# A change to a kernel

A Trainium2 kernel in Tile. Each change is traced through the code before it is run; then its result is given, and at the end why.

## The inputs

From the reference program:

~~~python
D_MODEL = 1024
BATCH = 1
SEQ = 256
DEPTH = 2
N_MIXERS = 2
N_HEADS = 16
HEAD_DIM = D_MODEL // N_HEADS
MOBA_BLOCK = 256
MOBA_TOPK = 3
Q_CHUNK = 32
ROPE_THETA = 10000.0
CONV_WIDTH = 3
D_FF = 2816
RMS_EPS = 1e-6
NEG_INF = -1e30
N_CONV_LAYERS = (DEPTH + 1) // 2
N_ATTN_LAYERS = DEPTH // 2
kernel_name = "hybrid_shortconv_moba_convffn"
_drawn_inputs = setup_inputs
def setup_inputs(seed: int = 0) -> dict:
    key = jax.random.key(seed)
    ks = jax.random.split(key, 16)
    D = D_MODEL
    f32 = jnp.float32
    def nrm(k, shape, scale):
        return jax.random.normal(k, shape, dtype=f32) * scale
    return {
        "x": nrm(ks[0], (BATCH, SEQ, D), 1.0),
        "mix_norm": 1.0 + nrm(ks[1], (DEPTH, D), 0.02),
        "sc_w_in": nrm(ks[2], (N_CONV_LAYERS, D, 3 * D), D ** -0.5),
        "sc_w_conv": nrm(ks[3], (N_CONV_LAYERS, CONV_WIDTH, D), CONV_WIDTH ** -0.5),
        "sc_w_out": nrm(ks[4], (N_CONV_LAYERS, D, D), D ** -0.5),
        "moba_w_qkv": nrm(ks[5], (N_ATTN_LAYERS, D, 3 * D), D ** -0.5),
        "moba_w_o": nrm(ks[6], (N_ATTN_LAYERS, D, D), D ** -0.5),
        "ffn_norm": 1.0 + nrm(ks[7], (DEPTH, D), 0.02),
        "ffn_w_up": nrm(ks[8], (DEPTH, D, 2 * D_FF), D ** -0.5),
        "ffn_w_conv": nrm(ks[9], (DEPTH, CONV_WIDTH, 2 * D_FF), CONV_WIDTH ** -0.5),
        "ffn_w_down": nrm(ks[10], (DEPTH, D_FF, D), D_FF ** -0.5),
        "final_norm": 1.0 + nrm(ks[11], (D,), 0.02),
    }
def setup_inputs(seed=0):
    import zlib
    import numpy as np
    out = dict(_drawn_inputs(seed))
    spreads = {}
    factors = {'ffn_norm': 3.469, 'final_norm': 2.827}
    for name, (base, spread) in spreads.items():
        noise = np.random.default_rng([zlib.crc32(name.encode()), seed]).standard_normal(out[name].shape)
        drawn = base * np.exp(spread * noise) if base else spread * noise
        out[name] = __import__('jax').numpy.asarray(drawn.astype(out[name].dtype))
    for name, factor in factors.items():
        out[name] = (out[name] * factor).astype(out[name].dtype)
    return out
~~~

## The kernel

This version passes the check below.

~~~python
from contextlib import ExitStack
from functools import partial
import numpy as np
import concourse.bass as bass
import concourse.tile as tile
from concourse import mybir
from concourse._compat import with_exitstack
F32 = mybir.dt.float32
F32R = mybir.dt.float32r
AF = mybir.ActivationFunctionType
ALU = mybir.AluOpType
P = 128
D = 1024
T = 256
DFF = 2816
NH = 16
HD = 64
ND = D // P
NF = DFF // P
EPS = 1e-6
NEG = -1e30
U = 1024
LAG_MIX = 3
LAG_FFN = 4
NG = 4
GROUPS = 4
LOADS = 4
SPLITS = 6
NBIG = 14
NT = 10
LINE = 128
INPUTS_AT = {0: 0, "out": 0, 1: 0, "down0": 0, 2: 0, "o": 0, 3: 0, "down1": 0}
NPS = 7
def in_turn(w):
    return w.reshape(*w.shape[:-1], -1, 2).swapaxes(-1, -2).reshape(w.shape)
WARM = 7
FIRST = [(0, ((0, 0),)), (0, ((0, 1), (0, 2)))]
FIRST += [(k, tuple((j, i) for i in range(3))) for k, j in ((0, 1), (1, 0), (1, 1))]
FIRST += [(k, tuple((j, i) for j in range(2) for i in range(3))) for k in range(2, ND)]
def weight_plan():
    plan = [("first", n) for n in range(len(FIRST))]
    for j in range(ND):
        if j > 1:
            plan += [("in", 0, 1, j), ("in", 0, 2, j), ("in", 0, 0, j)]
        if j >= LAG_MIX:
            plan.append(("out", 0, j - LAG_MIX))
    plan += [("out", 0, j) for j in range(ND - LAG_MIX, ND)]
    for layer in range(2):
        if layer == 1:
            for g in range(GROUPS):
                plan += [(n, g, half) for n in "qk" for half in range(2)]
                if g in (0, GROUPS - 1):
                    plan += [("v", g // 2, c) for c in range(4)]
            plan += [("o", m) for m in range(ND)]
        for j in range(NF):
            plan += [("up", layer, 0, j), ("up", layer, 1, j)]
            if j >= LAG_FFN:
                plan.append(("down", layer, j - LAG_FFN))
        plan += [("down", layer, j) for j in range(NF - LAG_FFN, NF)]
    return plan
PLAN = weight_plan()
INDEX = {k: i for i, k in enumerate(PLAN)}
NU = len(PLAN)
def weights_at(u, part):
    n = PLAN[u]
    if n[0] == "v" or n[:2] == ("down", 1):
        return 64
    if n[0] == "up" and n[1] == 1 and n[3] > LAG_FFN:
        return 16 if part == "lo" else 48
    second = {"first": n[1] % 2, "in": n[2:3] == (2,), "out": True, "down": False, "up": n[2:3] == (1,)}
    return 16 if second.get(n[0], n[-1] % 2) else 48
WIDTH = [P * len(FIRST[k[1]][1]) if k[0] == "first" else U for k in PLAN]
CHUNKS = [[0, 1, 2, 3, 4], [5, 6], [7, 8], [9, 10]]
while CHUNKS[-1][-1] + 1 < NU:
    _s = CHUNKS[-1][-1] + 1
    CHUNKS.append(list(range(_s, min(_s + 2, NU))))
CHUNK_OF = {u: (c, sum(WIDTH[v] for v in us if v < u)) for c, us in enumerate(CHUNKS) for u in us}
CHUNK_WIDTH = [sum(WIDTH[u] for u in us) for us in CHUNKS]
CHUNK_START = [P * sum(CHUNK_WIDTH[:c]) for c in range(len(CHUNKS))]
class InOrder:
    def __init__(self, tc, engine):
        self.tc, self.engine, self.last = tc, engine, None
    def __getattr__(self, name):
        f = getattr(self.engine, name)
        def call(*args, **kw):
            r = f(*args, **kw)
            if self.last is not None:
                self.tc.add_manual_dep(
                    r.ins,
                    self.last.name,
                    mybir.DependencyInfo(
                        mybir.DependencyClass.NoSync, mybir.DependencyReason.DATA
                    ),
                    reason="issue order",
                )
            self.last = r.ins
            return r
        return call
@with_exitstack
def trunk(ctx: ExitStack, tc: tile.TileContext, x, wall, small, ropes, masks, final, out):
    nc = tc.nc
    V, S, G, E, Q = (
        InOrder(tc, e) for e in (nc.vector, nc.scalar, nc.gpsimd, nc.tensor, nc.sync)
    )
    cp = ctx.enter_context(tc.tile_pool(name="cp", bufs=1))
    wp = ctx.enter_context(tc.tile_pool(name="wp", bufs=LOADS))
    ap_ = ctx.enter_context(tc.tile_pool(name="act", bufs=2))
    pp = ctx.enter_context(tc.tile_pool(name="pp", bufs=4, space=bass.MemoryType.PSUM))
    head = cp.tile([P, NG * ND + 2 * T], F32, name="head")
    gn_c = head[:, : NG * ND]
    xt = [head[:, NG * ND :].rearrange("p (a t) -> p a t", a=2)]
    xt += [cp.tile([P, 2, T], F32, name=f"xt{i}") for i in range(1, 4)]
    sm = cp.tile([P, 3 * ND + 2 * 3 * 2 * NF], F32, name="sm")
    rope = cp.tile([P, 3, T], F32, name="rope")
    mk = cp.tile([P, P + T], F32, name="mk")
    ones = cp.tile([P, P], F32, name="ones")
    eps = cp.tile([P, 80], F32, name="eps")[:, 0:1]
    ones_r = cp.tile([P, P + 80], F32R, name="ones_r")[:, :P]
    def line(pool, w, off=0, dtype=F32, **kw):
        return pool.tile([P, -(-(off + w) // LINE) * LINE], dtype, **kw)[:, off : off + w]
    class Turned:
        def __init__(self, places):
            self.columns = places.rearrange("p a i -> p i a")
            self.places = places
    def by_place(v):
        return v.rearrange("p (i a) -> p a i", a=2)
    def turned(**kw):
        return Turned(ap_.tile([P, T], F32R, **kw).rearrange("p (a i) -> p a i", a=2))
    def gain(i, m):
        return gn_c[:, i * ND + m : i * ND + m + 1]
    def mix_tap(t, j):
        o = t * ND + j
        return sm[:, o : o + 1]
    def ffn_tap(layer, t, half, j):
        o = 3 * ND + ((layer * 3 + t) * 2 + half) * NF + j
        return sm[:, o : o + 1]
    state = {"dma": 0, "split": 0}
    raw, hi, lo = {}, {}, {}
    def load_chunk(queue=None):
        c = state["dma"]
        state["dma"] += 1
        w = CHUNK_WIDTH[c]
        raw[c] = wp.tile([P, w], F32, name=f"raw{c}", tag="raw", bufs=LOADS)
        if queue is None:
            load_part(Q, c, 0, w)
    def load_part(queue, c, a, b):
        s = CHUNK_START[c]
        src = wall[s : s + P * CHUNK_WIDTH[c]].rearrange("(p f) -> p f", p=P)
        queue.dma_start(raw[c][:, a:b], src[:, a:b])
    def load_unit(queue, u):
        c, o = CHUNK_OF[u]
        load_part(queue, c, o, o + WIDTH[u])
    def load_x(queue, *ks):
        o = NG * ND
        a, b = o + ks[0] * T if ks[0] else 0, o + (ks[-1] + 1) * T
        if ks[-1] < 2:
            dst = head[:, a:b]
        else:
            dst = xt[ks[0] // 2][:, ks[0] % 2 : ks[-1] % 2 + 1, :].rearrange("p a t -> p (a t)")
        queue.dma_start(dst, x[:, a:b])
    def split_next(later=False):
        u = state["split"]
        if u >= NU:
            return
        state["split"] += 1
        c, o = CHUNK_OF[u]
        while state["dma"] <= min(c + LOADS - 1, len(CHUNKS) - 1):
            load_chunk()
        w = WIDTH[u]
        src = raw[c][:, o : o + w]
        at = {n: weights_at(u, n) for n in ("hi", "lo")}
        hi[u], lo[u] = (
            line(wp, U + 127 - at[n], at[n], F32R, name=f"{n}{u}", tag=n, bufs=SPLITS)[:, :w]
            for n in ("hi", "lo")
        )
        if u < 2:
            V.tensor_copy(hi[u], src)
            V.tensor_sub(lo[u], src, hi[u].bitcast(F32))
            if u == 0:
                scaled(0, (0,), nm0)
            return
        S.activation(hi[u], src, AF.Copy)
        low = partial(V.tensor_sub, lo[u], src, hi[u].bitcast(F32))
        if later:
            return low
        low()
    def unit(key):
        u = INDEX[key]
        while state["split"] <= u:
            split_next()
        return hi[u], lo[u]
    tasks = []
    def spawn(*gens):
        tasks.extend(gens)
    def slot(splits=1, ahead=True):
        for _ in range(splits if ahead else 0):
            split_next()
        def place(g):
            return g.__name__ != "gathered", (g.__name__ == "rotate") == ahead
        for g in sorted(tasks, key=place):
            if next(g, StopIteration) is StopIteration:
                tasks.remove(g)
        for _ in range(0 if ahead else splits):
            split_next()
    def bank(name, tag="b"):
        return pp.tile([P, 2, T], F32, name=name, tag=tag, bufs=4)
    class Norm:
        def __init__(self):
            self.xh, self.xl, self.sq, self.total = [None] * ND, [None] * ND, [], None
            self.plain, self.both = [None] * ND, [None] * ND
    def xslice(m):
        return xt[m // 2][:, m % 2, :]
    def square(i, pair, nm):
        nm.sq.append(pair_tile(f"sq{i}_{pair}"))
        S.activation(nm.sq[-1], xt[pair], AF.Square)
    def sum_squares(i, nm, early=False):
        if early:
            a = nm.sq[0]
            for pair in range(1, 4):
                V.tensor_add(a, a, nm.sq[pair])
                yield
        else:
            a, b, c, d = nm.sq
            V.tensor_add(a, a, b)
            V.tensor_add(c, c, d)
            yield
            V.tensor_add(a, a, c)
        total = half_tile(f"total{i}")
        V.tensor_add(total, a[:, 0, :], a[:, 1, :])
        nm.total = [
            ap_.tile([P, T], F32R, name=f"total{c}{i}", tag=f"total{c}", bufs=1) for c in "hl"
        ]
        V.tensor_copy(nm.total[0], total)
        V.tensor_sub(nm.total[1], total, nm.total[0].bitcast(F32))
    def scaled(i, ms, nm):
        for m in ms:
            tile_ = ap_.tile([P, 2 * T], F32R, name=f"x{i}_{m}", tag=f"x{m}", bufs=1)
            if i == 2:
                x_ = xslice(m).rearrange("p (a i) -> p a i", a=2)
                parts = tile_.rearrange("p (c a i) -> p c a i", c=2, a=2)
                nm.plain[m] = tuple(tile_[:, c * T : (c + 1) * T] for c in range(2))
            else:
                x_ = by_place(xslice(m))
                parts = tile_.rearrange("p (a c i) -> p c a i", c=2, a=2)
                nm.both[m] = tile_.rearrange("p (a i) -> p i a", a=2)
            xh, xl = (Turned(parts[:, c]) for c in range(2))
            h, l = xh.places, xl.places
            S.activation(h, x_, AF.Copy, scale=gain(i, m))
            V.scalar_tensor_tensor(
                l, x_, gain(i, m), h.bitcast(F32), op0=ALU.mult, op1=ALU.subtract
            )
            nm.xh[m], nm.xl[m] = xh.columns, xl.columns
    def prep(i, pair, nm, splits=2):
        scaled(i, (2 * pair, 2 * pair + 1), nm)
        if pair:
            square(i, pair - 1, nm)
        if pair == 3:
            square(i, pair, nm)
            sums = sum_squares(i, nm)
            next(sums)
            for _ in range(splits):
                split_next()
            next(sums, None)
    def table(func):
        t = line(ap_, 1, name="table", tag="table", bufs=1)
        S.activation(t, ones[:, 0:1], func)
    def finish_norm(i, nm, squared=False, tag="b"):
        ps = bank(f"ss{i}", tag=tag)
        for part, total in enumerate(nm.total):
            E.matmul(
                ps[:, 0, :], ones_r, total, start=part == 0, stop=part == 1, skip_group_check=True
            )
        rms = line(ap_, T, name=f"rms{i}", tag="rms", bufs=1)
        S.activation(rms, ps[:, 0, :], AF.Sqrt, bias=eps, scale=1.0 / D)
        nm.r = line(ap_, T, name=f"rstd{i}", tag="rstd", bufs=2)
        V.reciprocal(nm.r, rms)
        if squared:
            nm.r2 = ap_.tile([P, T], F32, name=f"rstd2{i}", tag="rstd2", bufs=1)
            V.tensor_mul(nm.r2, nm.r, nm.r)
    def by_token(nm):
        nm.rc = line(ap_, 2, name="rc", tag="rc", bufs=1)
        diagonal = half_tile("diagonal")
        for t in range(2):
            V.tensor_tensor_reduce(
                diagonal[:, :P], nm.r[:, t * P : (t + 1) * P], ident,
                op0=ALU.mult, op1=ALU.add, scale=1.0, scalar=0.0, accum_out=nm.rc[:, t : t + 1],
            )
    def passes(dst, w, a, start, stop):
        wh, wl = w
        ah, al = a
        kw = {"skip_group_check": True}
        E.matmul(dst, wh, ah, start=start, stop=False, **kw)
        E.matmul(dst, wh, al, start=False, stop=False, **kw)
        E.matmul(dst, wl, ah, start=False, stop=stop, **kw)
    def project(dst, w, nm, ks=range(ND), start=True):
        wh, wl = w
        for k in ks:
            s = slice(k * P, (k + 1) * P)
            passes(
                dst, (wh[:, s], wl[:, s]), (nm.xh[k], nm.xl[k]), start=start and k == 0, stop=k == ND - 1
            )
    def project_both(dst, w, nm, ks=range(ND)):
        wh, wl = w
        kw = {"skip_group_check": True}
        for k in ks:
            s = slice(k * P, (k + 1) * P)
            E.matmul(
                dst.rearrange("p c t -> p (c t)"), wh[:, s], nm.both[k], start=k == 0, stop=False, **kw
            )
            E.matmul(dst[:, 0, :], wl[:, s], nm.xh[k], start=False, stop=k == ND - 1, **kw)
    class Accum:
        def __init__(self, name):
            self.b = [bank(f"{name}{i}", tag="a") for i in range(4)]
        def add(self, key, a, first, last, ms=range(ND)):
            wh, wl = unit(key)
            for m in ms:
                s = slice(m * P, (m + 1) * P)
                passes(
                    self.b[m // 2][:, m % 2, :],
                    (wh[:, s], wl[:, s]),
                    a,
                    start=first and m % 2 == 0,
                    stop=last,
                )
        def finish(self, keys, parts, then):
            for pair in range(4):
                for m in (2 * pair, 2 * pair + 1):
                    for n, (key, a) in enumerate(zip(keys, parts)):
                        self.add(key, a, False, n == len(keys) - 1, [m])
                V.tensor_add(xt[pair], xt[pair], self.b[pair])
                if pair:
                    then(pair - 1)
            then(3)
    class TokenAccum:
        def __init__(self, name):
            self.b = [
                [bank(f"{name}{t}{h}").rearrange("p a t -> p (a t)") for h in range(2)]
                for t in range(2)
            ]
        def seed(self, t, h, x):
            S.activation(self.b[t][h], x, AF.Copy)
        def add(self, key, a, first, last, ts=range(2), cols=((0, 512), (512, D))):
            wh, wl = (w.rearrange("p (h a i) -> p h i a", h=2, a=2) for w in unit(key))
            kw = {"skip_group_check": True}
            for t in ts:
                ah, al = (v[:, t * P : (t + 1) * P] for v in a)
                for c0, c1 in cols:
                    s = (slice(None), c0 // 512, slice(c0 % 512 // 2, (c0 % 512 + c1 - c0) // 2))
                    if c0 == self.CUT:
                        dst = self.end
                    else:
                        dst = self.b[t][c0 // 512][:, c0 % 512 : c0 % 512 + c1 - c0]
                    E.matmul(dst, ah, wh[s], start=False, stop=False, **kw)
                    E.matmul(dst, al, wh[s], start=False, stop=False, **kw)
                    E.matmul(dst, ah, wl[s], start=False, stop=last, **kw)
        CUT = 768
        def finish(self, keys, parts, then):
            self.end = bank("end", tag="a")[:, 0, :]
            S.activation(self.end, self.b[1][1][:, self.CUT - 512 :], AF.Copy)
            both, last = ((0, 512), (512, D)), len(keys) - 1
            norm = self.norm(0, self.b[0], (0, 512, D))
            for n, (key, a) in enumerate(zip(keys, parts)):
                for cols in both:
                    self.add(key, a, False, n == last, [0], [cols])
                    if n == last:
                        next(norm)
            cuts = (0, 512, self.CUT, D)
            b = (self.b[1][0], self.b[1][1][:, : self.CUT - 512], self.end)
            norm = self.norm(1, b, cuts)
            for cols in zip(cuts, cuts[1:]):
                for n, (key, a) in enumerate(zip(keys, parts)):
                    self.add(key, a, False, n == last, [1], [cols])
                next(norm)
        def norm(self, t, b, cuts):
            ss, rms, r = (
                ap_.tile([P, 4], F32, name=f"{n}4_{t}", tag=f"{n}4", bufs=2)
                for n in ("ss", "rms", "r")
            )
            of = [pair_tile(f"of{t}{h}").rearrange("p a t -> p (a t)") for h in range(2)]
            of = [of[c // 512][:, c % 512 : c % 512 + e - c] for c, e in zip(cuts, cuts[1:])]
            gains = [gain_row[:, c:e] for c, e in zip(cuts, cuts[1:])]
            sq = pair_tile(f"sq4_{t}").rearrange("p a t -> p (a t)")
            last = len(b) - 1
            for n, v in enumerate(b):
                square = sq[:, : cuts[n + 1] - cuts[n]]
                S.activation(square, v, AF.Square, scale=D**-0.5, accum_out=ss[:, n : n + 1])
                if n == last:
                    break
                V.tensor_mul(of[n], v, gains[n])
                so_far = ss[:, n : n + 1]
                V.tensor_scalar(
                    ss[:, 3:4], so_far, EPS if n == 0 else ss[:, 3:4], None, op0=ALU.add
                )
                yield
            S.activation(rms[:, 0:1], ss[:, last : last + 1], AF.Sqrt, bias=ss[:, 3:4])
            V.reciprocal(r[:, 0:1], rms[:, 0:1])
            rows = out[t * P : (t + 1) * P]
            S.activation(of[0], of[0], AF.Copy, scale=r[:, 0:1])
            V.scalar_tensor_tensor(
                of[last], b[last], r[:, 0:1], gains[last], op0=ALU.mult, op1=ALU.mult
            )
            (S if t else Q).dma_start(rows[:, 0:512], of[0])
            Q.dma_start(rows[:, cuts[last] : D], of[last])
            if last == 2:
                V.tensor_scalar(of[1], of[1], r[:, 0:1], None, op0=ALU.mult)
                Q.dma_start(rows[:, cuts[1] : cuts[2]], of[1])
            yield
    def split_act(h, l, v):
        S.activation(h, v, AF.Copy)
        V.tensor_sub(l, v, h.bitcast(F32))
    def half_tile(name):
        return ap_.tile([P, T], F32, name=name, tag="t", bufs=NT)
    def pair_tile(name):
        return ap_.tile([P, 2, T], F32, name=name, tag="big", bufs=NBIG)
    def split_turned(name, v):
        h, l = (turned(name=name + c, tag="ps" + c, bufs=NPS) for c in "hl")
        split_act(h.places, l.places, by_place(v))
        return h.columns, l.columns
    def split_tiles(name, kind):
        return tuple(
            line(ap_, T, INPUTS_AT[kind], F32R, name=name + c, tag="ps" + c, bufs=NPS) for c in "hl"
        )
    def taps(*parts):
        for y, src, w in parts:
            S.activation(y, src, AF.Copy, scale=w(2))
        for t in (1, 0):
            o = 2 - t
            for y, src, w in parts:
                V.scalar_tensor_tensor(
                    y[:, o:], src[:, : T - o], w(t), y[:, o:], op0=ALU.mult, op1=ALU.add
                )
    V.memset(ones, 1.0)
    V.memset(eps, EPS)
    V.tensor_copy(ones_r, ones)
    for _ in range(4):
        load_chunk("by unit")
    load_unit(Q, 0)
    load_x(S, 0)
    load_unit(S, 1)
    load_unit(Q, 2)
    load_x(Q, 1)
    load_unit(Q, 3)
    load_unit(Q, 4)
    load_x(Q, 2)
    load_unit(Q, 5)
    load_x(Q, 3)
    load_unit(Q, 6)
    load_x(Q, 4, 5)
    load_unit(Q, 7)
    load_unit(Q, 8)
    load_x(Q, 6, 7)
    load_unit(Q, 9)
    load_unit(Q, 10)
    Q.dma_start(sm, small)
    ident = mk[:, 0:P]
    causal1 = mk[:, P : P + T]
    causal0 = causal1[:, P:T]
    table(AF.Sqrt)
    nm0 = nm = Norm()
    busy = bank("busy", tag="a")
    for _ in range(WARM):
        E.matmul(busy[:, 0, :P], ones, ones, start=True, stop=True)
    ys = {}
    def mix_cv(j, cv_ps, out_y):
        cn, cv, y = (half_tile(f"{n}{j}") for n in ("cn", "cv", "y"))
        V.tensor_mul(cn, cv_ps[:, 0, :], nm0.r2)
        V.tensor_mul(cv, cv_ps[:, 1, :], cn)
        yield
        taps((y, cv, lambda t: mix_tap(t, j)))
        G.tensor_mul(y, y, nm0.r)
        out_y.append(y)
    def mix_b(j, b_ps, in_y, wait=1):
        for _ in range(wait):
            yield
        yb = half_tile(f"yb{j}")
        V.tensor_mul(yb, b_ps[:, 0, :], in_y[0])
        yield
        ys[j] = split_turned(f"ys{j}", yb)
    firsts = [(bank(f"cv{j}", tag="a"), bank(f"b{j}", tag="a")) for j in range(2)]
    sums = sum_squares(0, nm, True)
    for n, (k, cols) in enumerate(FIRST):
        if k and cols[0] == (0, 0):
            scaled(0, (k,), nm)
            unit(("first", n))
            if k % 2 == 0:
                square(0, k // 2 - 1, nm)
            if k in (5, 7):
                next(sums)
        wh, wl = unit(("first", n))
        three = [(wh, nm.xh[k]), (wh, nm.xl[k]), (wl, nm.xh[k])]
        for w, x_ in three if n else three[::2] + three[1:2]:
            for c, (j, i) in enumerate(cols):
                E.matmul(
                    firsts[j][i // 2][:, i % 2, :],
                    w[:, c * P : (c + 1) * P],
                    x_,
                    start=k == 0 and w is wh and x_ is nm.xh[k] and i != 1,
                    stop=k == 7 and w is wl,
                    skip_group_check=True,
                )
    square(0, 3, nm)
    for _ in sums:
        pass
    for _ in range(3):
        split_next()
    finish_norm(0, nm, squared=True)
    for j, (cv_ps, b_ps) in enumerate(firsts):
        box = []
        spawn(mix_cv(j, cv_ps, box), mix_b(j, b_ps, box, 2 + j))
    for j in range(2, ND):
        cv_ps, b_ps, box = bank(f"cv{j}"), bank(f"b{j}"), []
        project(cv_ps[:, 0, :], unit(("in", 0, 1, j)), nm)
        slot(1 + (j in (4, 7)))
        project(cv_ps[:, 1, :], unit(("in", 0, 2, j)), nm, start=False)
        spawn(mix_cv(j, cv_ps, box))
        slot()
        project(b_ps[:, 0, :], unit(("in", 0, 0, j)), nm)
        spawn(mix_b(j, b_ps, box))
        slot()
        if j >= LAG_MIX:
            if j == LAG_MIX:
                acc = Accum("mo")
            acc.add(("out", 0, j - LAG_MIX), ys[j - LAG_MIX], j == LAG_MIX, False)
            slot()
    for j in range(ND - LAG_MIX, ND - 2):
        acc.add(("out", 0, j), ys[j], False, False)
        slot()
    while tasks:
        slot(0)
    nm = Norm()
    acc.finish(
        [("out", 0, j) for j in (ND - 2, ND - 1)],
        [ys[j] for j in (ND - 2, ND - 1)],
        lambda pair: prep(1, pair, nm),
    )
    def ffn(layer, nm, i, then):
        acc, ps = (TokenAccum if then is None else Accum)(f"fo{layer}"), {}
        gus = {}
        tag = "ab"[then is not None]
        gns = {}
        def gathered(j, h):
            S.activation(gns[j][:, h, :], gus[j][h][:, 1, :], AF.Copy)
            V.tensor_add(gns[j][:, h, :], gus[j][h][:, 0, :], gns[j][:, h, :])
            yield
        def whole(j):
            gn, y = gns.pop(j), pair_tile(f"gy{layer}_{j}")
            s, p = half_tile(f"s{layer}_{j}"), half_tile(f"p{layer}_{j}")
            V.tensor_mul(gn, gn, nm.r[:, None, :].to_broadcast([P, 2, T]))
            yield
            taps(*((y[:, h, :], gn[:, h, :], partial(ffn_tap, layer, half=h, j=j)) for h in range(2)))
            yield
            S.activation(s, y[:, 0, :], AF.Silu)
            V.tensor_mul(p, s, y[:, 1, :])
            yield
            if layer == 0:
                ps[j] = split_turned(f"ps{layer}_{j}", p)
                return
            ps[j] = split_tiles(f"ps{layer}_{j}", f"down{layer}")
            split_act(*ps[j], p)
        for j in range(NF):
            if layer == 0 and j == 2:
                Q.dma_start(rope, ropes)
                Q.dma_start(mk, masks)
            gu = gus[j] = [bank(f"gu{layer}_{j}_{h}", tag=tag) for h in range(2)]
            gns[j] = pair_tile(f"gn{layer}_{j}")
            wg, wu = unit(("up", layer, 0, j)), unit(("up", layer, 1, j))
            if j == 0:
                for ks in ((0, 1), (2, 3), (4, 5), (6, 7)):
                    project_both(gu[0], wg, nm, ks)
                    project_both(gu[1], wu, nm, ks)
                spawn(gathered(0, 0), gathered(0, 1))
                if then is None:
                    spawn(turn(acc))
                slot()
                slot()
            else:
                project_both(gu[0], wg, nm)
                spawn(gathered(j, 0))
                slot()
                project_both(gu[1], wu, nm)
                spawn(gathered(j, 1))
                if j == 1:
                    finish_norm(i, nm, tag=tag)
                    table(AF.Silu)
                    spawn(whole(0))
                spawn(whole(j))
                slot()
            if j >= LAG_FFN:
                acc.add(("down", layer, j - LAG_FFN), ps[j - LAG_FFN], j == LAG_FFN, False)
                slot()
        last = range(NF - 2 - (then is None), NF)
        for j in range(NF - LAG_FFN, last[0]):
            acc.add(("down", layer, j), ps[j], False, False)
            slot()
        while tasks:
            slot(0)
        table(AF.Sqrt)
        acc.finish([("down", layer, j) for j in last], [ps[j] for j in last], then)
    nm2 = Norm()
    ffn(0, nm, 1, lambda pair: prep(2, pair, nm2))
    nm = nm2
    vts = cp.tile([P, 2, NH, HD], F32, name="vts")
    vt = [vts[:, t] for t in range(2)]
    ohl = line(ap_, 4 * ND * T // 2, INPUTS_AT["o"], F32R, name="ohl", tag="ohl", bufs=1)
    ohl = ohl.rearrange("p (c g a t) -> p c g a t", c=2, a=2, t=T)
    qkr, probs, pts, os_, held = {}, {}, {}, {}, []
    def rotate(n, g, i, ps):
        a, b = pair_tile(f"{n}a{g}"), pair_tile(f"{n}b{g}")
        def product(dst, half, turns):
            V.tensor_mul(
                dst.rearrange("p c (a i) -> p c a i", a=2),
                by_place(ps[half][:, i, :])[:, None].to_broadcast([P, 2, 2, T // 2]),
                turns.rearrange("p c (a i) -> p c a i", a=2),
            )
        product(a, 0, rope[:, 1:3, :])
        yield
        product(b, 1, rope[:, 0:2, :])
        V.tensor_add(a, a, b)
        qkr[n, g] = a
    def group(g):
        ps = [bank(f"qk{g}_0"), None]
        for i, n in enumerate("qk"):
            if g == 0 and i == 0:
                ps[1] = bank(f"qk{g}_1")
                units = [unit((n, g, half)) for half in range(2)]
                for ks in ((0, 1), (2, 3), (4, 5), (6, 7)):
                    for half in range(2):
                        project(ps[half][:, 0, :], units[half], nm, ks)
            for half in range(2):
                if ps[half] is None:
                    ps[half] = bank(f"qk{g}_{half}")
                if g or i:
                    project(ps[half][:, i, :], unit((n, g, half)), nm, start=i == 0)
                if half == 0:
                    (held.append if g == 0 else spawn)(rotate(n, g, i, ps))
                slot(ahead=g < 2)
                yield
    def v_stage(half):
        vps = [bank(f"v{half}_{t}").rearrange("p a t -> p (a t)") for t in range(2)]
        for c in range(4):
            wh, wl = (
                w.rearrange("p (k a i) -> p k i a", k=2, a=2) for w in unit(("v", half, c))
            )
            for k2 in range(2):
                k = 2 * c + k2
                s = (slice(None), k2)
                for t in range(2):
                    ts_ = slice(t * P, (t + 1) * P)
                    xh, xl = (x_[:, ts_] for x_ in nm.plain[k])
                    kw = {"skip_group_check": True}
                    E.matmul(vps[t], xh, wh[s], start=k == 0, stop=False, **kw)
                    E.matmul(vps[t], xl, wh[s], start=False, stop=False, **kw)
                    E.matmul(vps[t], xh, wl[s], start=False, stop=k == 7, **kw)
            if c == 3:
                spawn(evac_v(half, vps))
            slot(ahead=half == 0)
            yield
    def evac_v(half, vps):
        for t in range(2):
            S.activation(
                vt[t][:, half * 8 : half * 8 + 8, :],
                vps[t].rearrange("p (h d) -> p h d", d=HD),
                AF.Copy,
                scale=nm.rc[:, t : t + 1],
            )
        yield
    SPANS = ((0, T, 1), (T, T + P, 0))
    def scores(g):
        q, k = qkr.pop(("q", g)), qkr.pop(("k", g))
        ps = [bank(f"s{g}_{h}", tag="a").rearrange("p a t -> p (a t)") for h in range(4)]
        for half in range(2):
            for c0, c1, t in SPANS:
                for h in range(4):
                    rows = slice(32 * h, 32 * h + 32)
                    E.matmul(
                        ps[h][:, c0:c1],
                        q[rows, half, t * P : (t + 1) * P],
                        k[rows, half, : c1 - c0],
                        start=half == 0 and t == 1,
                        stop=half == 1,
                        skip_group_check=True,
                    )
        spawn(softmax(g, ps))
        if g:
            next(tasks[-1])
    def softmax(g, ps):
        sm = [pair_tile(f"sm{g}_{h}").rearrange("p a t -> p (a t)") for h in range(4)]
        mx, nmx, sums, inv = (
            line(ap_, 8, name=f"{n}{g}", tag=n) for n in ("mx", "nmx", "sums", "inv")
        )
        parts = [(2 * h + t, h, slice(c0, c1)) for h in range(4) for c0, c1, t in SPANS]
        for c, h, cols in parts:
            V.tensor_tensor_reduce(
                sm[h][:, cols], ps[h][:, cols], causal1 if c % 2 else causal0,
                op0=ALU.add, op1=ALU.max, scale=1.0, scalar=NEG, accum_out=mx[:, c : c + 1],
            )
            if c % 4 == 2:
                two = slice(2 * h - 2, 2 * h + 2)
                V.tensor_scalar(nmx[:, two], mx[:, two], -(HD**-0.5), None, op0=ALU.mult)
        if g == 0:
            yield
        for c, h, cols in parts:
            v = sm[h][:, cols]
            S.activation(
                v, v, AF.Exp, bias=nmx[:, c : c + 1], scale=HD**-0.5, accum_out=sums[:, c : c + 1]
            )
        yield
        V.reciprocal(inv, sums)
        for c, h, cols in parts:
            v = sm[h][:, cols]
            V.tensor_scalar(v, v, inv[:, c : c + 1], None, op0=ALU.mult)
        probs[g] = sm
    def transpose(g):
        sm = probs.pop(g)
        pts[g] = []
        for h in range(4):
            pt = bank(f"pt{g}_{h}", tag="a").rearrange("p a t -> p (a t)")
            E.transpose(pt[:, 0:P], sm[h][:, T : T + P], ident)
            E.transpose(pt[:, P:T], sm[h][:, 0:P], ident)
            E.transpose(pt[:, T : T + P], sm[h][:, P:T], ident)
            sb = pair_tile(f"ptsb{g}_{h}").rearrange("p a t -> p (a t)")[:, : T + P]
            S.activation(sb, pt[:, : T + P], AF.Copy)
            pts[g].append(sb)
    def values(g, now=False):
        pt = pts.pop(g)
        o = bank(f"o{g}")
        for e in range(2):
            for t in range(2):
                for h in (2 * e, 2 * e + 1):
                    E.matmul(
                        o[h % 2 * HD : (h % 2 + 1) * HD, e, t * P : T],
                        vt[t][:, 4 * g + h, :],
                        pt[h][:, T * t : T * t + (T if t == 0 else P)],
                        start=e == 0 and t == 0,
                        stop=t == 1,
                        skip_group_check=True,
                    )
        hl = [ohl[:, c, g].rearrange("p e (a i) -> p e a i", a=2) for c in range(2)]
        for e in range(2):
            os_[2 * g + e] = tuple(v[:, e].rearrange("p a i -> p i a") for v in hl)
        def split_values():
            split_act(*hl, o.rearrange("p e (i a) -> p e a i", a=2))
            yield
        spawn(split_values())
        if now:
            next(tasks[-1])
    def stage(*gens):
        for g in gens:
            yield from g
    steps = stage(group(0), v_stage(0))
    for n, _ in enumerate(steps):
        if n == 2:
            finish_norm(2, nm)
            V.tensor_mul(rope, rope, nm.r[:, None, :].to_broadcast([P, 3, T]))
            spawn(*held)
            table(AF.Exp)
        if n == 5:
            by_token(nm)
        if n == 7:
            scores(0)
    for g in range(1, GROUPS):
        last = g == GROUPS - 1
        steps = stage(group(g), *([v_stage(1)] if last else []))
        for n, _ in enumerate(steps):
            if n == 0 and g > 1:
                scores(g - 1)
                values(g - 2)
            if n == 3:
                transpose(g - 1)
            if n == 4:
                scores(g)
    transpose(GROUPS - 1)
    ao = [bank(f"ao{pair}") for pair in range(2)]
    def part(m, ks):
        ps = ao[m // 2]
        wh, wl = unit(("o", m))
        for k in ks:
            s = slice(k * P, (k + 1) * P)
            passes(
                ps[:, m % 2, :],
                (wh[:, s], wl[:, s]),
                os_[k],
                start=m % 2 == 0 and k == 0,
                stop=k == ND - 1,
            )
    early = range(ND // 2)
    part(0, early)
    part(1, early)
    split_next()
    values(GROUPS - 2, True)
    values(GROUPS - 1, True)
    table(AF.Sqrt)
    part(2, early)
    ao += [bank(f"ao{pair}", tag="a") for pair in range(2, 4)]
    blocks = vts.rearrange("p t n d -> p (t n d)").rearrange("p (j m a) -> p j m a", m=ND, a=32)
    rest = {}
    def turn_pair(pair):
        V.transpose(
            blocks[:, :, 2 * pair : 2 * pair + 2, :].rearrange("p j m a -> p m j a"),
            xt[pair].rearrange("p m (j a) -> p m j a", a=32),
        )
    def turn(acc):
        turn_pair(3)
        yield
        rows = blocks.rearrange("p (t q) m a -> p t q (m a)", t=2)
        moved = rest["moved"]
        for i in range(4):
            for q in range(4):
                Q.dma_start(
                    moved[32 * q : 32 * q + 32, :, i * T : (i + 1) * T], rows[32 * i : 32 * i + 32, :, q]
                )
            if i % 2:
                yield
        for _ in range(3):
            yield
        for t in range(2):
            for h in range(2):
                acc.seed(t, h, moved[:, t, h * 2 * T : (h + 1) * 2 * T])
            yield
    nm = Norm()
    for pair in range(4):
        for m in (2 * pair, 2 * pair + 1):
            part(m, range(ND // 2 if m < 3 else 0, ND))
            if m % 2 == 0:
                low = split_next(later=True)
        V.tensor_add(xt[pair], xt[pair], ao[pair])
        low()
        scaled(3, (2 * pair, 2 * pair + 1), nm)
        slot()
        if pair:
            square(3, pair - 1, nm)
            turn_pair(pair - 1)
    square(3, 3, nm)
    for _ in sum_squares(3, nm):
        pass
    late = line(ap_, 4 * ND * T // 2, 0, F32, name="late", tag="ohl", bufs=1)
    rest["moved"] = late[:, : 2 * D].rearrange("p (t c) -> p t c", t=2)
    gain_row = late[:, 2 * D : 3 * D]
    Q.dma_start(gain_row, final.to_broadcast([P, D]))
    ffn(1, nm, 3, None)
def shape_constants():
    half = HD // 2
    inv = np.float32(10000.0) ** (-np.arange(half, dtype=np.float32) / np.float32(half))
    ang = np.arange(T, dtype=np.float32)[:, None] * inv.astype(np.float32)[None, :]
    cos, sin = np.cos(ang).T, np.sin(ang).T
    c4, s4 = np.concatenate([cos] * 4, 0), np.concatenate([sin] * 4, 0)
    ropes = np.stack([-s4, c4, s4], 1).astype(np.float32)
    masks = np.zeros((P, P + T), np.float32)
    masks[:, :P] = np.eye(P)
    row, col = np.arange(P)[:, None], np.arange(P)[None, :]
    masks[:, 2 * P : 3 * P] = np.where(col <= row, 0.0, NEG)
    return ropes, masks
def kernel(**inputs):
    import concourse.bacc as bacc
    from concourse.bass_utils import run_bass_kernel_spmd
    a = {k: np.asarray(v) for k, v in inputs.items()}
    order = np.arange(D).reshape(4, ND, 32).transpose(1, 0, 2).reshape(-1)
    for k in ("x", "mix_norm", "ffn_norm", "sc_w_out", "moba_w_o"):
        a[k] = a[k][..., order]
    for k in ("sc_w_in", "ffn_w_up", "moba_w_qkv"):
        a[k] = a[k][:, order]
    a["ffn_w_down"] = [a["ffn_w_down"][0][:, order], a["ffn_w_down"][1]]
    def columns(w, c):
        return w[:, c].reshape(ND, P, len(c)).transpose(1, 0, 2)
    def head_columns(base, g, half):
        h = base + 4 * g * HD + np.arange(4 * HD).reshape(4, 2, HD // 2)
        return h[:, half].reshape(-1)
    def weight(key):
        kind = key[0]
        if kind == "first":
            k, cols = FIRST[key[1]]
            w = a["sc_w_in"][0].reshape(ND, P, 3, ND, P)[k][:, [1, 2, 0]]
            return np.stack([w[:, i, j] for j, i in cols], 1)
        if kind == "in":
            return columns(a["sc_w_in"][0], key[2] * D + key[3] * P + np.arange(P))
        if kind == "out":
            return a["sc_w_out"][0][key[2] * P : (key[2] + 1) * P]
        if kind == "up":
            return columns(a["ffn_w_up"][key[1]], key[2] * DFF + key[3] * P + np.arange(P))
        if kind == "down":
            w = a["ffn_w_down"][key[1]][key[2] * P : (key[2] + 1) * P]
            return in_turn(w.reshape(P, 2, 512)) if key[1] else w
        if kind == "v":
            w = a["moba_w_qkv"][0][:, 2 * D + key[1] * 512 : 2 * D + (key[1] + 1) * 512]
            return in_turn(w.reshape(ND, P, 512)[2 * key[2] : 2 * key[2] + 2].transpose(1, 0, 2))
        if kind in "qk":
            return columns(a["moba_w_qkv"][0], head_columns(D * "qk".index(kind), *key[1:]))
        return columns(a["moba_w_o"][0], key[1] * P + np.arange(P))
    units = [np.ascontiguousarray(weight(k)).reshape(P, -1) for k in PLAN]
    wall = np.concatenate(
        [np.concatenate([units[u] for u in us], 1).reshape(-1) for us in CHUNKS]
    )
    gains = np.stack([a["mix_norm"][0], a["ffn_norm"][0], a["mix_norm"][1], a["ffn_norm"][1]])
    small = np.concatenate(
        [a["sc_w_conv"][0].reshape(3 * ND, P), a["ffn_w_conv"].reshape(2 * 3 * 2 * NF, P)]
    ).T
    ropes, masks = shape_constants()
    x = a["x"][0].T.reshape(ND, P, T).transpose(1, 0, 2).reshape(P, ND * T)
    arrays = {
        "x": np.concatenate([gains.reshape(NG * ND, P).T, x], 1),
        "wall": wall,
        "small": small,
        "ropes": ropes,
        "masks": masks,
        "final": a["final_norm"].reshape(1, D),
    }
    arrays = {k: np.ascontiguousarray(v) for k, v in arrays.items()}
    nc = bacc.Bacc("TRN2", target_bir_lowering=False, num_devices=1)
    args = [
        nc.dram_tensor(n, v.shape, mybir.dt.from_np(v.dtype), kind="ExternalInput").ap()
        for n, v in arrays.items()
    ]
    args.append(nc.dram_tensor("out", (T, D), F32, kind="ExternalOutput").ap())
    with tile.TileContext(nc) as tc:
        trunk(tc, *args)
    r = run_bass_kernel_spmd(nc, [arrays], core_ids=[0])
    got = np.asarray(r.results[0]["out"])
    return np.ascontiguousarray(got.reshape(1, T, D))
~~~

## The check

Each version is built for the chip and then run in the instruction-level simulator with its race detector on. The run must end, and the outputs must be finite and agree with the reference within bounds. A version can fail by a data race, a semaphore race, a deadlock, NaN or inf, wrong values, a read of memory that it has not written, or a refusal by the build. The simulator fills memory that was never written with NaN and refuses most reads of bytes that still belong to an earlier tile. Tile gives a tile its slot at its first write; tiles of one tag take their slots in the order in which the code first writes them, while other ready work may be reordered; a deadlock over slots is found when the kernel is built.

## Change 1, to the kernel above

~~~diff
--- before.py
+++ after.py
@@ -327,6 +327,8 @@
                 for m in (2 * pair, 2 * pair + 1):
                     for n, (key, a) in enumerate(zip(keys, parts)):
                         self.add(key, a, False, n == len(keys) - 1, [m])
+                if pair == 0 and state["split"] < INDEX[keys[0]] + SPLITS - 1:
+                    split_next()
                 V.tensor_add(xt[pair], xt[pair], self.b[pair])
                 if pair:
                     then(pair - 1)
@@ -576,7 +578,7 @@
             else:
                 project_both(gu[0], wg, nm)
                 spawn(gathered(j, 0))
-                slot()
+                slot(layer == 1 or j < NF - 1)
                 project_both(gu[1], wu, nm)
                 spawn(gathered(j, 1))
                 if j == 1:
~~~

### Trace

1. The hunks, in order.
 - Hunk 1, `Accum.finish`: after the two `add` loops of pair 0, `if pair == 0 and state["split"] < INDEX[keys[0]] + SPLITS - 1: split_next()`. It can touch one slot each of tags `hi` and `lo` (6 slots), a `raw` chunk (4 slots) and the S, V and Q queues.
 - Hunk 2, `ffn`: the first slot of each trip j >= 1 becomes `slot(layer == 1 or j < NF - 1)`. The boolean is the argument `splits`.

2. Are the names and the boolean legal? `range(splits if ahead else 0)` with `False` gives no trip, with `True` one; `ahead` stays True. Task stepping in `slot` does not depend on `splits`. `state` and `split_next` come from the enclosing `trunk` and are defined before `Accum`; `INDEX` and `SPLITS` are module names. The keys passed, `("out", 0, 6)` and `("down", 0, 20)`, are both in `PLAN`. Nothing fails here in Python.

3. Does hunk 1 fire in the mixer's finish? `FIRST` has 2+3+6 = 11 entries, units 0..10; j=2 takes 11..13; j=3 takes 14..17; four per j follow up to 33 at j=7; out5, out6, out7 are 34, 35, 36. The split count is 11 after `FIRST` and 14 after the three extra calls. j=2 adds 3 (17), j=3 adds 4 (21), j=4 adds 5 (26), j=5 and 6 add 4 each (34), j=7 adds 5 (39), out5 adds 1 (40). The test is 40 < 35+5, false. The mixer is unchanged; `prep` adds two, giving 42.

4. FFN layer 0. Units start at 37. j=0: 37, 38, two splits (44). j=1..3: two units and two splits each (50). j=4: 45..47 consumed, three splits (53). From j=5 each trip consumes three and splits three. At j=21 the trip begins at unit 96 with count 53+16*3 = 101. Without the change the count would go to 104 there, then 106 after down18 (99) and down19 (100).

5. With hunk 2, j=21's first slot makes no split. The other two make units 101 and 102, so the count is 103; the slots after down18 and down19 make 103 and 104, count 105. Does any consumer now find its unit missing? j=21 uses 96, 97, 98; the tail uses 99, 100; finish uses 101 and 102. All are below the count when `unit` asks, and `unit` would split on demand anyway.

6. Finish of layer 0: `INDEX[("down", 0, 20)]` is 101, and 105 < 106 is true. Unit 105 is split after pair 0's matmuls. Which tile gave up its slot? 105-6 = 99, down18, whose last matmul was queued on E before `finish` began. Could E be stuck behind S? Pair 0's matmuls need only units 101 and 102, and `ps[20]`, `ps[21]`, all produced earlier on S and V (`while tasks: slot(0)` has drained). So `S.activation(hi[105], ...)` waits only for earlier work, and no cycle through the in-order queues forms.

7. The raw ring. Past the first chunk, chunks are (5,6), (7,8), and so on, hence (105,106). Splitting 105 triggers loads through c+3, chunk (111,112), which takes the slot of (103,104). Splits 103 and 104 were issued at the tail slots, so their readers on S and V precede it. Chunk (105,106) itself was requested when 99 was split. Closed by `while state["dma"] <= min(c + LOADS - 1, ...)`.

8. The next splits: `prep(2, 3, ...)` runs at `then(3)`, after all adds. It takes 106 and 107, replacing 100 and 101; 101's last read, pair 3's `add`, is already queued. The count becomes 108, exactly what 106+2 gave without the change. Attention and layer 1 therefore see an identical state; layer 1 passes `True`, one split, and `TokenAccum.finish` is a separate method.

9. Neighbours. The new S copy sits behind `table(AF.Sqrt)`; does it need a different table set? The Trainium skill's ScalarE page says that copy appears in every set, so no wrong table is read. `V.tensor_sub` reads `hi[105]` after the S write, a dependency Tile tracks, and touches SBUF only, so the following `V.tensor_add` out of PSUM meets no new bank access. Order of first writes in `hi`, `lo` and `raw` stays ascending by unit. No shape or offset alters, so no space grows.

10. Weighing: the change delays one split (each of 101..105 comes one slot later) and restores the count within `finish`. The riskiest access is the write of `hi[105]` over down18's slot; it is closed by `acc.add(("down", layer, j), ps[j], False, False)` being issued ahead of `acc.finish`. No fault was found on any path; the forecast is a pass.

Verdict before the run: it passes the check (chance of passing: 96 in 100).

### Result

The version passed the check.

## Why change 1 passed

A near version deadlocked:

~~~text
DeadlockException: Deadlock detected!
Tile hi133_4493 (needed by I-4495, InstActivation from kernel.py::86) is waiting for a slot of tag 'hi' of pool 'wp' (bufs=6); all of that tag's slots are held by hi127_4256, hi128_4286, hi129_4330, hi130_4401, hi131_4419, hi132_4437.
Tile raw69_4570 (needed by I-4571, InstDMACopy from kernel.py::86) is waiting for a slot of tag 'raw' of pool 'wp' (bufs=4); all of that tag's slots are held by raw65_4254, raw66_4328, raw67_4417, raw68_4491.
If the tiles on a line above must be live at the same time, raise bufs= for their tag or give some of them another tag.
  line 916, in kernel: with tile.TileContext(nc) as tc:
~~~

From that version to this one:

~~~diff
--- before.py
+++ after.py
@@ -328,5 +328,5 @@
                     for n, (key, a) in enumerate(zip(keys, parts)):
                         self.add(key, a, False, n == len(keys) - 1, [m])
-                if state["split"] < INDEX[keys[0]] + SPLITS:
+                if pair == 0 and state["split"] < INDEX[keys[0]] + SPLITS - 1:
                     split_next()
                 V.tensor_add(xt[pair], xt[pair], self.b[pair])
@@ -579,5 +579,5 @@
                 project_both(gu[0], wg, nm)
                 spawn(gathered(j, 0))
-                slot()
+                slot(layer == 1 or j < NF - 1)
                 project_both(gu[1], wu, nm)
                 spawn(gathered(j, 1))
~~~

The risk is a split surplus carried into attention. Units 103..126 feed q, k and v, one split per step over 24 steps; 127..134 are the `("o", m)` units.

In this version the mixer test is 40 < 40, so nothing is added. Layer 0 enters `finish` with 105, 105 < 106 adds one, and `prep` adds two: 108. After 24 steps the count is 132. The `split_next()` after `part(1, early)` then makes unit 132, which takes over from unit 126, a finished v unit.

The near guard, `< INDEX[keys[0]] + SPLITS`, fires in the mixer (40 < 41). The surplus survives layer 0 (107 < 107 is false, then 109) and gives 133, so the same call needs `hi133`. The message shows `hi127` to `hi132` holding all six slots. `hi127` is released only after `part(0, ...)` reads its second half, which needs `os_[4..7]`. The `split_act` producing those is behind the blocked `S.activation` in S's order (cycle read from the code).

`raw69` likely only follows: it needs `raw65`, chunk (133, 134), to be split. Rule, from code and message: slots of `hi` number `SPLITS`, and a split must not need one whose reader waits on later S work. The guard's `- 1` keeps it; the passing kernel also reaches 108.

On a chip. No chip run of this version is shown, and a pass in the simulator leaves that open.

The trace in hindsight. The forecast was right. Step 8 decided it: after `prep` the count is 108, "exactly what 106+2 gave without the change", so attention starts in the old state. Recounted: 40 in the mixer, 101 at j=21, 105 before `finish`, 106 after the added split, 108 after `prep`; all agree. Step 8 did not follow the count to the `("o", m)` units, where one extra split would jam, and it did not need to, because the state is equal. The build, which went through, settles the doubts of steps 6 and 7 about slots of `hi`, `lo` and `raw`.

To carry over. When a change moves or adds split-ahead calls here, carry the split count to the later place where `bufs` slots are all held by tiles with a pending read, and compare it with the passing count there.
